# A change to a kernel

A Trainium2 kernel in raw Bass. Each change is traced through the code before it is run; then its result is given, and at the end why.

## The inputs

From the reference program:

~~~python
D_MODEL = 1024
BATCH = 1
SEQ = 512
DEPTH = 1
SB_HEADS = 8
SB_HEAD_DIM = 64
SB_WIDTH = SB_HEADS * SB_HEAD_DIM
SB_BLOCK = 128
GLA_HEADS = 4
GLA_DK = 64
GLA_DV = 128
GLA_KW = GLA_HEADS * GLA_DK
GLA_VW = GLA_HEADS * GLA_DV
GLA_RANK = 16
GLA_TAU = 16.0
GLA_CHUNK = 64
D_FF = 2816
CONV_WIDTH = 3
EPS = 1e-6
IN_SIZES = (SB_WIDTH, SB_WIDTH, SB_WIDTH,
            GLA_KW, GLA_KW, GLA_VW, GLA_VW,
            GLA_RANK,
            D_MODEL, D_MODEL)
IN_TOTAL = sum(IN_SIZES)
DEPTH_2 = 2
N_MIXERS = 2
N_A_LAYERS = (DEPTH_2 + 1) // 2
N_B_LAYERS = DEPTH_2 // 2
CHUNK = 128
GATE_WIDTH = D_MODEL
GATE_GROUPS = 8
GATE_GROUP_DIM = GATE_WIDTH // GATE_GROUPS
WINDOW_DILATIONS = ((128, 1), (512, 4), (2048, 16))
N_DIL_GROUPS = len(WINDOW_DILATIONS)
ATT_HEADS = 8
HEAD_DIM = 64
ATT_WIDTH = ATT_HEADS * HEAD_DIM
N_BUCKETS = 32
MAX_EXACT = N_BUCKETS // 2
REL_MAX_DISTANCE = max(w for w, _ in WINDOW_DILATIONS)
D_FF_2 = 4 * D_MODEL
NEG_INF = -1e30
def setup_inputs(seed=0):
    out = dict(first_inputs(seed))
    for name, value in second_inputs(seed + 1).items():
        if name != "x":
            out[name + "_2"] = value
    return out
def setup_inputs(seed=0):
    import zlib
    import numpy as np
    out = dict(_drawn_inputs(seed))
    spreads = {}
    factors = {'b_gate': 8.0,
     'b_alpha': 2.968,
     'gla_norm_g': 6.777,
     'norm_ffn_g': 3.176,
     'conv_b': 8.0,
     'a_ln_g_2': 2.889,
     'a_ln_b_2': 7.053}
    for name, (base, spread) in spreads.items():
        noise = np.random.default_rng([zlib.crc32(name.encode()), seed]).standard_normal(out[name].shape)
        drawn = base * np.exp(spread * noise) if base else spread * noise
        out[name] = __import__('jax').numpy.asarray(drawn.astype(out[name].dtype))
    for name, factor in factors.items():
        out[name] = (out[name] * factor).astype(out[name].dtype)
    return out
~~~

## The kernel

This version passes the check below. Parts that the changes do not touch are left out, as marked.

~~~python
import math
from contextlib import ExitStack
import numpy as np
import concourse.bass as bass
from concourse import mybir
F32 = mybir.dt.float32
F32R = mybir.dt.float32r
ALU = mybir.AluOpType
ACT = mybir.ActivationFunctionType
AX = mybir.AxisListType.X
P = 128
T = 512
# ... lines 13 to 21 left out
UT = 8
# ... lines 23 to 152 left out
def build(nc, wst, xT, prm, cst, wup, wsT, bs, rb, onehot, fdram, out):
    es = ExitStack()
    with es:
# ... lines 156 to 239 left out
        with ExitStack() as m:
# ... lines 241 to 254 left out
            dp = sb("dp", [P, 2, 2, 256], F32, m)
            dpt = sb("dpt", [P, 2, 2, 512], F32R, m)
            fsb = dp[0:8, :, :, :].rearrange("p a b c -> p (a b c)")
            with ExitStack() as m2:
                ohs = sb("ohs", [97, 24 + 4 * 256], F32, m2)
            ohr = dpt[0:97, 0, :, :].rearrange("p a c -> p (a c)")
            rbr = dpt[0:97, 1, 0, 0:P]
# ... lines 262 to 389 left out
        s_dld = sem("bias_inputs_loaded")
        s_fst = sem("bias_rows_stored")
        s_bld = sem("bias_loaded")
        s_bhi = sem("bias_weights_split")
        s_boh = sem("bias_one_hot_rounded")
        s_bmm = sem("bias_rows_multiplied")
        s_bdv = sem("bias_rows_copied")
# ... lines 397 to 456 left out
        def _(pe):
# ... lines 458 to 466 left out
            def dense(u, a, groups, xs, i=None, us=0, as_=0, tick=None, banks=(0, 1), free=False):
                flat = [(g, t) for g, ts in enumerate(groups) for t in ts]
# ... lines 469 to 498 left out
            def loop(name, turns, nu, groups, xs, made, count, before=None, done=0, early=0, own=None):
                u, a, g = U0[name], A0[name], len(groups)
# ... lines 501 to 503 left out
                elif early:
# ... lines 505 to 507 left out
                    dense(u, a + 2, groups[2:], xs, free=own is not None)
                else:
                    dense(u, a, groups[:1], fresh(xs, made, count))
                    if before:
                        norm(before)
                        dense(u, a + 1, groups[1:2], xs)
                        dense(u, a + 2, groups[2:3], xs, banks=(THIRD_BANK,) * 2, free=True)
                        dense(u, a + 3, groups[3:], xs)
                    else:
                        dense(u, a + 1, groups[1:], xs)
                with pe.Fori(max(1, done // g), turns, 1) as i:
                    dense(u, a, groups, xs, i, nu, g)
# ... lines 520 to 749 left out
            def bias_rows():
                pe.wait_ge(s_bhi, 1)
                pe.wait_ge(s_boh, 1)
                for n in range(2):
                    ins = pe.matmul(bank(2 + n), rbr, ohr[:, n * T:(n + 1) * T], start=True, stop=True)
                ins.then_inc(s_bmm, 1)
            def mlp(layer, before):
                m_t = lambda k: hl(mh, k)
                for half in range(2):
# ... lines 759 to 762 left out
                    groups = [[(2 * m + k // UT, k % UT, k) for k in range(16)] for m in range(4)]
                    if layer and half:
                        last_down(groups, m_t)
                    else:
                        loop(f"down{layer}{half}", 2, 8, groups, m_t, s_r, R0[f"up{layer}{half}"])
# ... lines 768 to 783 left out
            def last_down(groups, xs):
                u, a = U0["down11"], A0["down11"]
                dense(u, a, groups[:1], fresh(xs, s_r, R0["up11"]))
                dense(u, a + 1, groups[1:], xs)
                dense(u + 8, a + 4, groups[:3], xs)
# ... lines 789 to 948 left out
        def _(act):
            chain = Chain(act, s_ach)
            def hi(u, i=None, s=0):
# ... lines 952 to 957 left out
                act.activation(whi[:, n % SLOTS, :], raw[:, n % 2, :], ACT.Copy).then_inc(s_hi, 1)
            def x_hi(m, xn, g, sn, i=None, s=0, mi=None):
# ... lines 960 to 962 left out
                if g is not None:
                    act.activation(xhi[:, m, :], hm, ACT.Copy, scale=par[:, 8 * g + m:8 * g + m + 1] if mi is None else
# ... lines 965 to 984 left out
            for m in range(KD):
# ... lines 986 to 990 left out
                act.activation(xhi[:, m, :], h[:, m, :], ACT.Copy, scale=par[:, 8 * G_MIX + m:8 * G_MIX + m + 1]).then_inc(s_xhi, 1)
# ... lines 992 to 1020 left out
            def outputs_swapped(p):
# ... lines 1022 to 1024 left out
                act.activation(swapped[0:DH, :], products_bank(p, 0)[DH:P, :], ACT.Copy)
                act.activation(swapped[DH:P, :], products_bank(p, 1)[0:DH, :], ACT.Copy).then_inc(s_swp, 1)
            def weights_hi(p, x):
                act.wait_ge(s_spe, 6 * p + 4 + x)
                act.activation(weights_pair(x)[0], turned_bank(p, x)[:, 0:CW], ACT.Copy).then_inc(s_swh, 1)
# ... lines 1030 to 1072 left out
                    hi(U0["ffin"] + 2 * m + 1, i, 4)
                    act.wait_ge(s_cv, at(m + 1, i, 2))
                    act.activation(gl[:, m, :], cv[:, m, :], ACT.Gelu_apprx_tanh).then_inc(s_ge, 1)
            act.wait_ge(s_gnc, 1)
            with act.Fori(0, 2, 1) as i:
                for m in range(4):
                    for j in range(3 * m, 3 * m + 3):
                        hi(U0["ffout"] + j, i, 12)
                    act.wait_ge(s_free, at(A0["ffout"] + m + 1, i, 4))
                    sn, k = S0["ffout"] + 2 * m, i * 4 + m
                    act.wait_ge(s_ss, at(sn, i, 8))
                    gain = lambda g: par[:, bass.ds(k + 8 * g, 1)]
                    act.activation(xhi[:, k, :], h[:, k, :], ACT.Copy, scale=gain(G_X1)).then_inc(s_xhi, 1)
                    act.activation(sq[:, 0, :], h[:, k, :], ACT.Square).then_inc(s_sqd, 1)
                    act.activation(sq[:, 1, :], h[:, k, :], ACT.Square, scale=gain(G_C1)).then_inc(s_sqd, 1)
            act.dma_start(wsf[:, :, :], wsT).then_inc(s_cld, 16)
            act.dma_start(bsb[:, :, :], bs.partition_broadcast(P)).then_inc(s_cld, 16)
            hi(U0["cgv"])
            hi(U0["cgv"] + 1)
            act.wait_ge(s_cts, 1)
            for n, e in enumerate((eps2, eps)):
                act.activation(rtk[:, NT * n:NT * n + NT], bank(7)[:, NT * n:NT * n + NT], ACT.Sqrt, bias=e[:, 0:1], scale=1.0 / D).then_inc(s_ctr, 1)
            hi(U0["cgv"] + 2)
            hi(U0["cgv"] + 3)
            act.wait_ge(s_ctk, 1)
            for f in range(2):
                if f:
                    for j in range(4, 8):
                        hi(U0["cgv"] + j)
                act.wait_ge(s_unit, U0["cgv"] + 4 * f + 4)
                for t in range(NT):
                    act.activation(vt[:, t, f * T:(f + 1) * T], bank(CG_BANKS[f][t]), ACT.Gelu, scale=rtk[:, t:t + 1]).then_inc(s_cac, 1)
            def v_hi(t):
                act.wait_ge(s_lnd, t + 1)
                act.activation(vr[:, 0, t, :], vt[:, t, :], ACT.Copy).then_inc(s_vhi, 1)
            def u_gelu(m):
                act.wait_ge(s_free, A0["cgu"] + m + 1)
                act.activation(uf[:, m, :], uf[:, m, :], ACT.Gelu).then_inc(s_gu, 1)
            hi(U0["cgu"])
            act.wait_ge(s_agg, 1)
            act.activation(mv[:, :, 2], mv[:, :, 1], ACT.Sqrt, bias=eps[:, 0:1]).then_inc(s_lns, 1)
            v_hi(0)
            v_hi(1)
            hi(U0["cgu"] + 1)
            v_hi(2)
            v_hi(3)
            def gated_hi(g):
                act.wait_ge(s_grw, g + 1)
                act.activation(ugh[:, g, :], rtm[:, g % 2, :], ACT.Copy).then_inc(s_uhi, 1)
            for m in range(2, KD):
                u_gelu(m - 2)
                hi(U0["cgu"] + m)
                for g in SPATIAL_BEHIND.get(m - 1, ()):
                    if g == KD - 2:
                        u_gelu(g)
                    gated_hi(g)
            u_gelu(KD - 1)
            gated_hi(KD - 1)
            residual("cgout", 2, 4, 4, G_MLP2, "cgout")
            def bias_load(m):
                g, x = m // 2, m % 2
                src = bass.AP(tensor=fdram.tensor, offset=4096 * x + 256 * g, ap=[[1, P], [1024, 4], [1, P]])
                act.dma_start((bias_a, bias_b)[x][:, :, g * P:(g + 1) * P], src).then_inc(s_bld, 16)
            def mlp(layer, g):
                for half in range(2):
                    up, dn = f"up{layer}{half}", f"down{layer}{half}"
                    first = UP_FIRST if layer == 1 and half == 0 else 8 if layer == 0 and half else 0
                    for m in range(first):
                        if layer == 0 or m >= 2:
                            hi(U0[up] + m)
                        act.wait_ge(s_free, A0[up] + m + 1)
                        act.activation(ms[:, m % 2, :], mr[:, m % 2, :], ACT.Square).then_inc(s_ms, 1)
                        if layer == 0:
                            if m == 0:
                                act.wait_ge(s_fst, 16)
                            bias_load(m)
                    with act.Fori(first // 4, 4, 1) as i:
                        for m in range(4):
                            hi(U0[up] + m, i, 4)
                            act.wait_ge(s_free, at(A0[up] + m + 1, i, 4))
# ... lines 1153 to 1159 stand in the diff
                                hi(U0[dn] + m, i, 8)
                    elif layer == 0:
                        residual(dn, 2, 8, 4, g, "down01")
                    else:
                        for m in range(KD - 1):
                            hi(U0[dn] + 2 * m)
                            hi(U0[dn] + 2 * m + 1)
                            act.wait_ge(s_free, A0[dn] + m + 1)
                            x_hi(m, None, None, S0["down11"] + m)
                        def last_square(half):
                            c = half_cols(half)
                            act.wait_ge(s_free, A0[dn] + KD + half)
                            act.activation(sq[:, (KD - 1) % 2, c], h[:, KD - 1, c], ACT.Square).then_inc(s_sqd, 1)
                        def last_rms(half):
                            t = half_tiles(half)
                            act.wait_ge(s_nmm, N0["down11"] + 1 + half)
                            act.activation(rtok[:, t[0]:t[-1] + 1], bank(7)[:, t[0]:t[-1] + 1], ACT.Sqrt, bias=eps[:, 0:1],
                                           scale=1.0 / D).then_inc(s_nsq, 1)
                        act.wait_ge(s_ss, S0[dn] + KD - 2)
                        for half in range(2):
                            last_square(half)
# ... lines 1181 to 1188 stand in the diff
                for k in (1, 2):
                    ins = act.activation(cAB[:, k, :, p, :], cAB[:, k, :, p, :], ACT.Exp)
                ins.then_inc(s_mex, 1)
            def attend(tick):
                if tick in OUT_HI_AT:
                    hi(U0["dilout"] + OUT_HI_AT[tick])
                if tick in SUMS_AT:
                    n = SUMS_AT[tick]
                    act.wait_ge(s_dpv, n + 1)
                    act.activation(step_out(n), sum_halves()[0], ACT.Copy).then_inc(s_dco, 1)
                if tick in TURN_AT:
                    n = TURN_AT[tick]
                    c0 = first_col(n)
                    act.wait_ge(s_dtr, n + 1)
                    if n >= 2:
                        act.wait_ge(s_dpv, n - 1)
                    hi3 = dpt[:, n % 2, 0, :].rearrange("p (x c) -> p x c", x=2)
                    act.activation(hi3[:, :, c0:], step_bank(n)[:, :, c0:], ACT.Copy).then_inc(s_dhi, 1)
                if tick in LOGITS_AT:
                    n = LOGITS_AT[tick]
                    p, part, t = step_of(n)
                    o, tt = (oA, t) if part else (oB, 3 - t)
                    c0 = first_col(n)
                    act.wait_ge(s_dlg, n + 1)
                    if n >= 2:
                        act.wait_ge(s_dtr, n - 1)
                    for x in range(2):
                        ins = act.activation(dp[:, n % 2, x, c0:], dl[:, n % 2, x, c0:], ACT.Exp, bias=o[:, tt, p, NMAX + x:NMAX + x + 1],
                                             accum_out=o[:, tt, p, DEN + x:DEN + x + 1])
                    ins.then_inc(s_dac, 1)
                if tick in RESCALE_AT:
                    factors(RESCALE_AT[tick])
            for k in range(36):
                hi(U0["dil"] + k)
                for q in range(TICKS):
                    attend(TICKS * k + q)
            for tick in range(TICKS * 36, LAST_TICK):
                attend(tick)
            for m in range(KD):
                if m == 1:
                    hi(U0["dilout"] + 3)
                act.wait_ge(s_free, A0["dilout"] + 4 + m + 1)
                x_hi(m, None, G_MLP2 + 1, S0["dilout"] + m)
            hi(U0["up10"])
            hi(U0["up10"] + 1)
            rms("dilout")
            mlp(1, None)
        @block.vector
        def _(dve):
            chain = Chain(dve, s_dch)
            def lo(u, i=None, s=0):
                n = u + LOOK
                if n >= NU:
                    return
                dve.wait_ge(s_hi, at(n + 1, i, s))
                dve.tensor_tensor(wlo[:, n % SLOTS, :], raw[:, n % 2, :], whi[:, n % SLOTS, :].bitcast(F32),
                                  ALU.subtract).then_inc(s_split, 1)
            def x_lo(m, xn, g, i=None, s=0, mi=None):
                dve.wait_ge(s_xhi, at(xn + 1, i, s))
                gain = par[:, 8 * g + m:8 * g + m + 1] if mi is None else par[:, bass.ds(mi + 8 * g, 1)]
                dve.scalar_tensor_tensor(xlo[:, m, :], h[:, m, :], gain, xhi[:, m, :].bitcast(F32), ALU.mult,
                                         ALU.subtract).then_inc(s_x, 1)
            def sums_split(name):
                dve.wait_ge(s_ss, S0[name] + KD)
                split(ssr[:, 0, :], ssr[:, 1, :], ssum[:, :], s_ssp)
            def inverse_rms(name):
                dve.wait_ge(s_nsq, N0[name] + 1)
                dve.reciprocal(rbc[:, :], rtmp[:, :]).then_inc(s_rb, 1)
                dve.wait_ge(s_rb, N0[name] + 1)
            def split(hi_, lo_, src, sem_=None):
                chain(dve.tensor_copy(hi_, src))
                ins = dve.tensor_tensor(lo_, src, hi_.bitcast(F32), ALU.subtract)
                if sem_ is None:
                    chain(ins)
                else:
                    ins.then_inc(sem_, 1)
            def residual(name, turns, nu, ng, g, own=None):
                u, a = U0[name], A0[name]
                step = nu // ng
                def group(m, b, i=None):
# ... lines 1269 to 1310 left out
            def outputs(p):
                for x in range(2):
# ... lines 1313 to 1316 left out
                    split(gatr[:, 2 * x, :], gatr[:, 2 * x + 1, :], gatt[:, x, :], s_gdv)
            before = None
            for what, p in DVE_GLA_PLAN:
# ... lines 1320 to 1338 left out
                elif what == "scale":
# ... lines 1340 to 1342 left out
                    split(gqk[:, 0, :], gqk[:, 1, :], gt[:, 0, :])
                    chain(dve.tensor_tensor(gt[:, 1, :], gf[:, 1, :], gt[:, 5, :], ALU.mult))
                    split(gqk[:, 2, :], gqk[:, 3, :], gt[:, 1, :])
                    dve.tensor_tensor(gt[:, 7, :], gf[:, 1, :], gt[:, 6, :], ALU.mult).then_inc(s_gdc, 1)
                elif what == "turn":
                    for n in range(3):
                        dve.wait_ge(s_gpe, E + 1 + n)
                        split(gtok[:, 2 * n, :], gtok[:, 2 * n + 1, :], bank(2 + n), s_gdv)
# ... lines 1351 to 1353 left out
                elif what == "states":
# ... lines 1355 to 1364 left out
                    split(gstr[:, 0, 1:8, :], gstr[:, 1, 1:8, :], gst[:, 1:8, :], s_gdv)
                    for x in range(2):
                        dve.wait_ge(s_gpo, 2 * p + x + 1)
                        split(gatr[:, 2 * x, :], gatr[:, 2 * x + 1, :], gatt[:, x, :], s_gdv)
# ... lines 1369 to 1373 left out
            def qk(u, a, p, which=(0, 1), ahead=True):
                for j in which:
# ... lines 1376 to 1384 left out
                    split(sqk[:, 2 * j, :], sqk[:, 2 * j + 1, :], dst, s_sqk)
# ... lines 1386 to 1401 left out
            for p in range(4):
# ... lines 1403 to 1434 left out
                if p == 3:
                    split(*ogla_pair(2), o_gla[:, 2, :], s_r)
                    dve.wait_ge(s_spe, E + 3)
                    for k in range(2):
                        split(*ogla_pair(k), o_gla[:, k, :], s_r)
                lo(u + SB_G)
                if p == 3:
                    gate_rows()
                    split(*ogla_pair(3), o_gla[:, 3, :], s_r)
# ... lines 1444 to 1461 left out
            for j in range(KD):
# ... lines 1463 to 1467 left out
                if j == 2:
                    dve.wait_ge(s_sob, 3)
                    for k in range(3):
                        split(xhi[:, k, :], xlo[:, k, :], o_sb[:, k, :], s_r)
# ... lines 1472 to 1477 left out
                if j >= 4:
                    lo(u)
                    for m in range(2):
                        f = 2 * j + m - KD
                        dve.wait_ge(s_yad, f + 1)
                        split(yr[:, 0, f, :], yr[:, 1, f, :], yf[:, m, :], s_r)
                if j == 2:
                    output(3)
                    split(xhi[:, 3, :], xlo[:, 3, :], swapped[:, :], s_r)
# ... lines 1487 to 1493 left out
            def hidden_tile(m, i=None):
# ... lines 1495 to 1511 left out
                split(hid[:, 0, k, :], hid[:, 1, k, :], gl[:, m, :], s_r)
# ... lines 1513 to 1528 left out
            split(wsr[:, 0, :, :], wsr[:, 1, :, :], wsf[:, :, :], s_wsr)
# ... lines 1530 to 1541 left out
                statistics(0, j)
            for t in range(NT):
                statistics(1, t)
            for t in range(NT):
                ins = dve.bn_aggr(mv[:, t, 0:2], st6[:, t, :, :].rearrange("p a b -> p (a b)"))
            ins.then_inc(s_agg, 1)
            lo(U0["cgu"])
            dve.wait_ge(s_cld, 32)
            dve.wait_ge(s_wsm, 1)
            for g in range(KD):
                ins = dve.scalar_tensor_tensor(bsb[:, g, :], bank(4 + g // 4)[:, g % 4 * P:(g % 4 + 1) * P], par[:, C_LNB + g:C_LNB + g + 1],
                                               bsb[:, g, :], ALU.mult, ALU.add)
            ins.then_inc(s_bs2, 1)
            dve.wait_ge(s_lns, 1)
            chain(dve.reciprocal(mv[:, :, 3], mv[:, :, 2]))
            def layer_norm(t):
                v = vt[:, t, :]
                dve.tensor_scalar(v, v, mv[:, t, 0:1], mv[:, t, 3:4], ALU.subtract, ALU.mult).then_inc(s_lnd, 1)
            def v_lo(t):
                dve.wait_ge(s_vhi, t + 1)
                dve.tensor_tensor(vr[:, 1, t, :], vt[:, t, :], vr[:, 0, t, :].bitcast(F32), ALU.subtract).then_inc(s_r, 1)
            def u_rows(m):
                a = A0["cgu"] + m
                rows(U0["cgu"] + m, a, uf[:, m, :], b=CGU_BANKS[a % 2])
            def gated(g):
                dve.wait_ge(s_spa, g + 1)
                dve.wait_ge(s_bs2, 1)
                if g >= 2:
                    dve.wait_ge(s_r, R0["ug"] + g - 1)
                halves = mixed_halves(g)
                m4 = rtm[:, g % 2, :].rearrange("p (t c) -> p t c", c=P)
                row = bsb[:, g:g + 1, :].to_broadcast([P, NT, P])
                gain = par[:, C_LNG + g:C_LNG + g + 1]
                chain(dve.scalar_tensor_tensor(m4, halves[:, :, 1, :], gain, row, ALU.mult, ALU.add))
                dve.scalar_tensor_tensor(m4, halves[:, :, 0, :], gain, m4, ALU.mult, ALU.add).then_inc(s_sgv, 1)
                dve.wait_ge(s_sgv, g + 1)
                dve.wait_ge(s_gu, g + 1)
                dve.tensor_tensor(rtm[:, g % 2, :], uf[:, g, :], rtm[:, g % 2, :], ALU.mult).then_inc(s_grw, 1)
            def gated_lo(g):
                dve.wait_ge(s_uhi, g + 1)
                dve.tensor_tensor(ugl[:, g, :], rtm[:, g % 2, :], ugh[:, g, :].bitcast(F32), ALU.subtract).then_inc(s_r, 1)
            layer_norm(0)
            layer_norm(1)
            u_rows(0)
            lo(U0["cgu"] + 1)
            v_lo(0)
            layer_norm(2)
            v_lo(1)
            layer_norm(3)
            u_rows(1)
            v_lo(2)
            v_lo(3)
            lo(U0["cgu"] + 2)
            for m in range(2, KD):
                u_rows(m)
                if m + 1 < KD:
                    lo(U0["cgu"] + m + 1)
                for g in SPATIAL_BEHIND.get(m, ()):
                    gated(g)
                for g in SPATIAL_BEHIND.get(m, ()):
                    gated_lo(g)
            residual("cgout", 2, 4, 4, G_MLP2)
            sums_split("cgout")
            inverse_rms("cgout")
            def mlp(layer, g):
                for half in range(2):
                    up, dn = f"up{layer}{half}", f"down{layer}{half}"
                    k0 = 32 * layer + 16 * half
                    def up_out(m, acc, i=None):
                        dve.wait_ge(s_unit, at(U0[up] + m + 1, i, 4))
                        dve.scalar_tensor_tensor(mr[:, m % 2, :], acc, 0.0, rbc[:, :], ALU.max, ALU.mult).then_inc(s_free, 1)
                    def up_split(m, i=None):
                        dve.wait_ge(s_ms, at(k0 + m + 1, i, 4))
                        k = m if i is None else i * 4 + m
                        split(mh[:, 0, k, :], mh[:, 1, k, :], ms[:, m % 2, :], s_r)
                    def up_unit(m, acc, i=None):
                        lo(U0[up] + m, i, 4)
                        up_out(m, acc, i)
                        up_split(m, i)
                    first = 0 if half else UP_FIRST if layer else 4
# ... lines 1622 to 1627 stand in the diff
                                lo(U0[up] + m)
                            up_out(m, up_bank(m))
                            if m:
                                up_split(m - 1)
                        if first:
                            up_split(first - 1)
                    with dve.Fori(first // 4, 4, 1) as i:
                        chain.loop(i, 4, first // 4)
                        for m in range(4):
                            up_unit(m, bank((A0[up] + m) % 2), i)
                        chain.end(4)
                    if half == 0:
                        if layer == 0:
                            dve.wait_ge(s_bmm, 1)
                            dve.tensor_copy(fsb[:, 0:T], bank(2)[0:8, :])
                            dve.tensor_copy(fsb[:, T:T + 256], bank(3)[32:40, 0:256])
                            dve.tensor_copy(fsb[:, T + 256:], bank(3)[64:72, 256:T]).then_inc(s_bdv, 1)
                        residual(dn, 2, 8, 4, None)
                    elif layer == 0:
                        residual_x(dn, g, "down01")
                    else:
                        for m in range(KD - 1):
                            lo(U0[dn] + 2 * m)
                            lo(U0[dn] + 2 * m + 1)
                            dve.wait_ge(s_unit, U0[dn] + 2 * m + 2)
                            hm = h[:, m, :]
                            dve.tensor_tensor(hm, hm, bank((A0[dn] + m) % 2), ALU.add).then_inc(s_free, 1)
                if layer == 0:
                    sums_split("down01")
                    inverse_rms("down01")
            def residual_x(dn, g, name):
# ... lines 1659 to 1669 stand in the diff
                u, a = U0["dil"] + k, A0["dil"] + k
                if j == 2:
                    rows(u, a, dvf[:, :], b=DIL_BANK if k == 2 else None)
                    return
                dve.wait_ge(s_unit, u + 1)
                dst = mtmp[:, j, :]
                back, acc, r = dst if j else dst[:, ::-1], bank(a % 2), rbc[:, :]
                if o < 2:
                    back = dst.rearrange("p (r q) -> p q r", r=4)
                    back = back if j else back[:, ::-1, ::-1]
                    acc, r = (v.rearrange("p (q r) -> p q r", r=4) for v in (acc, r))
                dve.scalar_tensor_tensor(back, acc, DH ** -0.5 if j == 0 else 1.0, r, ALU.mult,
                                         ALU.mult).then_inc(s_free, 1)
                dve.wait_ge(s_free, a + 1)
                if p and j == 0:
                    dve.wait_ge(s_dlo, 8 * p - (4 if o < 2 else 0))
                split(dqk[:, o, 2 * j, :], dqk[:, o, 2 * j + 1, :], dst, s_dqk)
            def rescale(p):
                dve.wait_ge(s_perm, 64 * (p + 1))
                dve.wait_ge(s_dlg, 8 * p + 8)
                nA, nB = oA[:, :, p, NMAX:ROW], oP[:, :, p, NMAX:ROW]
                chain(dve.tensor_tensor(cAB[:, 0, :, p, :], nA, nB, ALU.min))
                chain(dve.tensor_tensor(cAB[:, 1, :, p, :], cAB[:, 0, :, p, :], nA, ALU.subtract))
                dve.tensor_tensor(cAB[:, 2, :, p, :], cAB[:, 0, :, p, :], nB, ALU.subtract).then_inc(s_min, 1)
            def weights(p):
                c1, c2, c3 = (cAB[:, k, :, p, :] for k in (1, 2, 3))
                dA, dB = oA[:, :, p, DEN:NMAX], oP[:, :, p, DEN:NMAX]
                dve.wait_ge(s_mex, p + 1)
                dve.wait_ge(s_dac, 8 * p + 8)
                chain(dve.tensor_tensor(dA, dA, c1, ALU.mult))
                chain(dve.tensor_tensor(dB, dB, c2, ALU.mult))
                chain(dve.tensor_tensor(dA, dA, dB, ALU.add))
                chain(dve.reciprocal(c3, dA))
                chain(dve.tensor_tensor(c1, c1, c3, ALU.mult))
                dve.tensor_tensor(c2, c2, c3, ALU.mult).then_inc(s_fac, 1)
                if p == 3:
                    dve.wait_ge(s_fac, 4)
                    dve.wait_ge(s_dof, STEPS)
                    chain(weigh(dve, 3, [(1, oA), (2, oP)])[1])
                    dve.tensor_tensor(oA[:, :, 3, 0:DEN], oA[:, :, 3, 0:DEN], oP[:, :, 3, 0:DEN], ALU.add).then_inc(s_mrg, 1)
            def add_part(m, part):
                if part == 0:
                    dve.wait_ge(s_dop, m + 1)
                elif m != LAST_PARTS[-1]:
                    dve.wait_ge(s_dop, 4 + LAST_PARTS.index(m) + 1)
                else:
                    dve.wait_ge(s_unit, U0["dilout"] + 4)
                if part and m == 0:
                    dve.wait_ge(s_free, A0["dilout"] + 4)
                dve.tensor_tensor(h[:, m, :], h[:, m, :], part_bank(m), ALU.add).then_inc(s_free, 1)
            def outputs_split(j, b):
                dve.wait_ge(s_otr, j + 1)
                b3 = bank(b).rearrange("p (t q) -> p t q", q=P)[:, :, ::-1]
                o_hi, o_lo = (o.rearrange("p (t q) -> p t q", q=P) for o in out_pair(j))
                split(o_hi, o_lo, b3, s_r)
            def probs_lo(n):
                c0 = first_col(n)
                hi3, lo3 = (dpt[:, n % 2, part, :].rearrange("p (x c) -> p x c", x=2) for part in range(2))
                dve.wait_ge(s_dhi, n + 1)
                dve.tensor_tensor(lo3[:, :, c0:], step_bank(n)[:, :, c0:], hi3[:, :, c0:].bitcast(F32),
                                  ALU.subtract).then_inc(s_dsp, 1)
            def logits_masked(n):
                p, part, t = step_of(n)
                o, tt = (oA, t) if part else (oB, 3 - t)
                c0 = first_col(n)
                b0 = 0 if part else 256
                z = logit_half(n)
                dve.wait_ge(s_dlo, bank_logits_done(n))
                if n >= 2:
                    dve.wait_ge(s_dac, n - 1)
                dve.tensor_tensor(dl[:, n % 2, :, c0:], z[:, :, c0:256], bias_of(p)[:, :, b0 + c0:b0 + 256],
                                  ALU.add).then_inc(s_dad, 1)
                dve.wait_ge(s_dad, n + 1)
                dve.tensor_reduce(o[:, tt, p, NMAX:ROW], dl[:, n % 2, :, c0:], AX, ALU.max, negate=True).then_inc(s_dlg, 1)
            def attend(tick):
                if tick in OUT_LO_AT:
                    lo(U0["dilout"] + OUT_LO_AT[tick])
                if PART_AT.get(tick - 1, 4) < 4:
                    add_part(PART_AT[tick - 1], 0)
                if tick in SUMS_AT:
# ... lines 1750 to 1756 left out
                if tick in V_SPLIT_AT:
# ... lines 1758 to 1761 left out
                    split(dvt[:, v % 3, 0, :], dvt[:, v % 3, 1, :], bank(7), s_dvs)
# ... lines 1763 to 1977 left out
~~~

## The check

Each version is built for the chip and then run in the instruction-level simulator with its race detector on. The run must end, and the outputs must be finite and agree with the reference within bounds. A version can fail by a data race, a semaphore race, a deadlock, NaN or inf, wrong values, a read of memory that it has not written, or a refusal by the build. The simulator fills memory that was never written with NaN and refuses most reads of bytes that still belong to an earlier tile.

## Change 1, to the kernel above

~~~diff
--- before.py
+++ after.py
@@ -1153,7 +1153,7 @@
                             act.activation(ms[:, m % 2, :], mr[:, m % 2, :], ACT.Square).then_inc(s_ms, 1)
                     if half == 0:
                         if layer == 0:
-                            act.wait_ge(s_bdv, 3)
+                            act.wait_ge(s_bdv, 2)
                             act.dma_start(fdram, fsb).then_inc(s_fst, 16)
                         with act.Fori(0, 2, 1) as i:
                             for m in range(8):
@@ -1181,8 +1181,6 @@
                             last_rms(half)
             act.dma_start(ohs[0:32, 0:24], rb).then_inc(s_dld, 16)
             act.dma_start(ohs[:, 24:], onehot).then_inc(s_dld, 16)
-            act.wait_ge(s_dld, 32)
-            act.activation(ohr, ohs[:, 24:], ACT.Copy).then_inc(s_boh, 1)
             mlp(0, G_MIX2 + 1)
             def factors(p):
                 act.wait_ge(s_min, p + 1)
@@ -1622,6 +1620,15 @@
                     if layer == 0:
                         for m in range(first):
                             up_unit(m, bank(THIRD_BANK if m == 2 else (A0[up] + m) % 2))
+                            if m == 1:
+                                dve.wait_ge(s_dld, 32)
+                                dve.wait_ge(s_bdv, 2)
+                                groups = ohs[0:33, 0:24].rearrange("p (g c) -> p g c", c=8)
+                                b_hi, b_lo = (rbr[32 * r:32 * r + 33, :].rearrange("p (g c) -> p g c", c=32)[:, 0:3, 0:8]
+                                              for r in (0, 2))
+                                split(b_hi, b_lo, groups, s_bhi)
+                            if m == 3:
+                                dve.tensor_copy(ohr, ohs[:, 24:]).then_inc(s_boh, 1)
                     else:
                         for m in range(first):
                             if m >= 2:
@@ -1659,11 +1666,6 @@
                 residual(dn, 2, 8, 4, g)
             dve.memset(rbr.bitcast(F32), 0.0).then_inc(s_bdv, 1)
             dve.memset(ohs[32:33, 0:24], NEG).then_inc(s_bdv, 1)
-            dve.wait_ge(s_dld, 32)
-            dve.wait_ge(s_bdv, 2)
-            groups = ohs[0:33, 0:24].rearrange("p (g c) -> p g c", c=8)
-            b_hi, b_lo = (rbr[32 * r:32 * r + 33, :].rearrange("p (g c) -> p g c", c=32)[:, 0:3, 0:8] for r in (0, 2))
-            split(b_hi, b_lo, groups, s_bhi)
             mlp(0, G_MIX2 + 1)
             def out_of_bank(k):
                 p, o, j = k // 9, k // 3 % 3, k % 3
~~~

### Trace

1. The hunks in order.
 - ACT, `mlp(0)` half 0: the wait before `act.dma_start(fdram, fsb)` drops from `s_bdv` 3 to 2. It touches `fsb` (rows 0 to 7 of `dp`), `fdram`, `s_bdv` and `s_fst`.
 - ACT, before `mlp(0, ...)`: the wait `s_dld` 32 and the ACT rounding of `ohs[:, 24:]` into `ohr` with its `s_boh` increment are removed.
 - DVE, up units of layer 0: after m == 1 come the waits `s_dld` 32 and `s_bdv` 2 and the split into `rbr` (`s_bhi`). After m == 3 comes the copy into `ohr` (`s_boh`).
 - DVE, before `mlp(0, ...)`: the same waits and split are removed. The two memsets that increment `s_bdv` stay.

2. The count of `s_bdv` in the printed code. `dve.memset(rbr.bitcast(F32), 0.0).then_inc(s_bdv, 1)` gives 1. `dve.memset(ohs[32:33, 0:24], NEG).then_inc(s_bdv, 1)` gives 2. In `mlp(0)` half 0, after the Fori, the copy `dve.tensor_copy(fsb[:, T + 256:], bank(3)[64:72, 256:T]).then_inc(s_bdv, 1)` gives 3. The hunks remove none of the three and add none. The old wait of 3 therefore named the end of the `fsb` copies, while a wait of 2 names only the two memsets, which run before `mlp(0)` begins.

3. Does anything else order the store behind the copies? ACT in half 0 has `first` = 0 (8 applies only when `half` is set), so it goes straight to `Fori(0, 4, 1)`.
 - First trip, m = 0: it waits for `s_free` at A0["up00"] + 1 and squares.
 - Middle trip, i = 2, m = 1: A0["up00"] + 10.
 - Last trip, i = 3, m = 3: A0["up00"] + 16. This is met by `up_out` of unit 15, whose instruction reads the up bank and writes `mr`.
 - ACT then issues Square 15 with `s_ms`, finds `s_bdv` already at 2, and issues the DMA.

4. DVE at the same point: `up_split` of unit 15 waits for that Square through `s_ms`, then runs the copy and the subtract into `mh`. Only then come `dve.wait_ge(s_bmm, 1)` and the three copies into `fsb`. The first `fsb` write is thus behind ACT's last Square, and ACT's DMA follows the same Square with no wait on anything DVE does after it. The DMA reads `fsb[0:8]` while, or before, those copies write it. The `hi` calls of the loop concern raw weights, and no printed increment from the `fsb` copies reaches them. The Trainium skill's overview page says that engines run in parallel and synchronize only through semaphores. No edge runs from copy to DMA, and none from DMA to copy, since DVE does not wait for `s_fst` there. This is an unordered read and write of the same SBUF bytes.

5. Does the stale read show another way? `bias_load` waits for `s_fst` 16 and reads `fdram`, so rows stored early would become the biases. Whether those bytes of `dp` were written earlier under another allocation is decided in left-out lines. Wrong values or NaN could follow, but the unordered pair exists regardless.

6. Removed ACT rounding: who raises `s_boh` now? PE's `bias_rows` waits for `s_bhi` 1 and `s_boh` 1. Each is raised once by DVE: for layer 0 half 0, `first` = 4, so m runs 0, 1, 2, 3 and both branches are taken. For half 1, `first = 0 if half`, so neither recurs. Layer 1 takes the `else` branch. Single increments meet single waits.

7. Can the later increments deadlock PE? DVE reaches m == 3's copy after `s_unit` for up unit 3 and `s_ms` for unit 3. If PE called `bias_rows` before giving unit 3, a cycle would form. The call site of `bias_rows` is left out, so this stays open. ACT does not depend on `s_boh`, and its Square for unit 3 waits only for weights and `s_free`.

8. The moved split. `ohs[0:32, 0:24]` and `ohs[:, 24:]` arrive by two DMAs of 16 each, and `s_dld` 32 is the full total of both, so partial arrivals cannot satisfy it. Row 32 of the first 24 columns comes from the memset, covered by `s_bdv` 2, as is the zeroing of `rbr`. The memset region is partition 32, columns 0 to 23. The first DMA ends at partition 31 and the second starts at column 24, so they do not overlap. `b_hi` starts at partition 0 and `b_lo` at 64. The subtract's two SBUF inputs, `groups` and `b_hi`, both start at partition 0, so the different-quadrant hazard of two inputs does not arise. `split` chains the copy before the subtract.

9. The moved rounding. `dve.tensor_copy(ohr, ohs[:, 24:])` has 97 partitions by 1024 columns on both sides, since `ohr` is `dpt[0:97, 0]` flattened from 2 by 512. The output is F32R and the source F32, both in SBUF, as in other DVE splits. DVE's own `s_dld` 32 wait at m == 1 stands ahead of it on that queue, so the one-hot rows have landed. `rbr` lies in `dpt[:, 1, 0]`, which is disjoint from `ohr`.

10. Chain count: the moved `split` makes one `chain` call, formerly before `mlp(0)` and now inside its prologue. Both positions precede `chain.loop(i, 4, first // 4)`, so the total entering the loop is unchanged. That also closes any doubt over the DVE chain semaphore.

11. Lifetime of `ohs`: it belongs to `m2` and its bytes may be reused. DVE now reads it later, in unit 3. Which tiles follow it is left out. Formerly a DMA into such bytes behind `s_fst` was also behind `s_bmm` and `s_boh` through `s_bdv` 3; that link is gone as well, though no overlap is shown.

12. Weighing. The certain fault is the `fsb` store: its wait of 2 is satisfied by memsets, and the three producing copies are later on DVE with nothing tying them to the DMA. The order of the last Square, `up_split`, `s_bmm` and the copies makes the DMA early on ordinary timing too. A PE deadlock is only possible and rests on unseen lines. Wrong biases would be a consequence of the same race. The forecast is a data race on `fsb` between the ACT-issued DMA and the DVE copies.

Verdict before the run: it fails with a data race (chance of passing: 3 in 100).

### Result

The version read memory that it had not written, or went out of bounds.

~~~text
RuntimeError: Attempt to read data for sbuf tensor dp (id: 81) accessed memory that's potentially conflicting with
  - ugl (line 157, 
~~~

## Trying a fix

Steps 4 and 5 found this fault: with `s_bdv` at 2 the DMA reads `fsb`, rows 0 to 7 of `dp`, before the three copies. The message names that read of `dp` and, as the other owner of the bytes, `ugl`, an earlier tile; the text is cut after line 157.

~~~diff
--- before.py
+++ after.py
@@ -1154,5 +1154,5 @@
                     if half == 0:
                         if layer == 0:
-                            act.wait_ge(s_bdv, 2)
+                            act.wait_ge(s_bdv, 3)
                             act.dma_start(fdram, fsb).then_inc(s_fst, 16)
                         with act.Fori(0, 2, 1) as i:
~~~

The third increment of `s_bdv` sits on the last of the three copies into `fsb`, so a wait of 3 puts the store behind that copy, as in the passing kernel. The moved split and rounding stay on the vector engine. The remaining risk is the unseen call of `bias_rows`: if the tensor engine reaches it before up unit 3 is given, the copy that raises `s_boh` never runs and the run deadlocks. Chance of passing: 82 in 100.

The patched version passed the check.

The run confirms that restoring the wait of 3 cures the fault; the patched version was not run on a chip. It gives up only the lowered count: the store needs the wait of 3 in order to read `fsb` after its copies. The moved split and rounding stay and passed together with that wait; neither move was run without the other. The deadlock that the forecast feared rested on the left-out call of `bias_rows` and did not occur.

## Why change 1 failed

The rule is the check's: most reads of bytes that still belong to an earlier tile are refused, and this DMA's read of `fsb` was. Before the change, the wait for the third increment of `s_bdv` protected the store, because that increment follows all three copies on DVE's queue. A chip could be harmed as well (not run): nothing there holds the store behind the copies, so `fdram` could receive old bytes, which `bias_load` then reads as biases.

The trace in hindsight. Steps 2 to 4 found the cause; the forecast failed on its kind. The unordered pair of step 4 is real, but what the run reports is the refused read. Step 5 asked "Does the stale read show another way?" and set the answer aside because other allocations of those bytes are unseen. Step 12 then ranked the race first without weighing the refusal.

The printed code says more: `dp` is allocated in the scope `m`, and no printed line writes it before the `fsb` copies. An early read therefore likely meets bytes without a `dp` write, and the stated check refuses that read itself. Only the name `ugl` needed the message.

Step 7 left a PE deadlock open. The patched version keeps the moved split and the moved `s_boh` copy and ran to its end, so it shows none. Step 11's lost link through `s_bdv` 3 is restored there.

To carry over. When a wait before a read is lowered, list which increments now satisfy it; if the dropped one marks the end of the buffer's first writes, weigh a refused read of an earlier tile's bytes, or a read of unwritten memory, beside a data race.
